# A change to a kernel

A Trainium2 kernel in raw Bass. Each change is traced through the code before it is run; then its result is given, and at the end why.

## The inputs

From the reference program:

~~~python
D_MODEL = 1024
BATCH = 1
SEQ = 256
DEPTH = 2
HEAD_DIM = 64
MIX_WIDTH = D_MODEL
FOX_HEADS = MIX_WIDTH // (2 * HEAD_DIM)
DSA_HEADS = MIX_WIDTH // (2 * HEAD_DIM)
MOBA_HEADS = MIX_WIDTH // HEAD_DIM
FOX_W = FOX_HEADS * HEAD_DIM
DSA_W = DSA_HEADS * HEAD_DIM
MOBA_W = MOBA_HEADS * HEAD_DIM
ROT_DIM = HEAD_DIM // 4
ROPE_THETA = 500000.0
Q_BLOCK = 128
IDX_HEADS = 8
IDX_DIM = 64
DSA_TOPK = 256
MOBA_BLOCK = 256
MOBA_TOPK = 3
MOBA_Q_CHUNK = 64
MEM_TOKENS = 256
MEM_HEADS = 4
MEM_HEAD_DIM = 64
MEM_W = MEM_HEADS * MEM_HEAD_DIM
D_FF = 2816
RMS_EPS = 1e-6
EVEN_SPLITS = (FOX_W, FOX_W, FOX_W, FOX_HEADS,
               DSA_W, DSA_W, DSA_W,
               IDX_HEADS * IDX_DIM, IDX_DIM, IDX_HEADS)
EVEN_IN = sum(EVEN_SPLITS)
EVEN_OFFSETS = tuple(sum(EVEN_SPLITS[:i + 1]) for i in range(len(EVEN_SPLITS) - 1))
kernel_name = 'hybrid_fox_dsa_moba_macaron'
~~~

The reference program's inputs, by name, type and shape:

~~~text
x: float32 [1, 256, 1024]
mem: float32 [1, 256, 1024]
ffn1_norm: float32 [2, 1024]
ffn1_w_in: float32 [2, 1024, 5632]
ffn1_w_out: float32 [2, 2816, 1024]
mix_norm: float32 [2, 1024]
even_w_in: float32 [1, 1024, 3664]
even_b_forget: float32 [1, 8]
fox_q_norm: float32 [1, 64]
fox_k_norm: float32 [1, 64]
dsa_q_norm: float32 [1, 64]
dsa_k_norm: float32 [1, 64]
odd_w_in: float32 [1, 1024, 3072]
moba_q_norm: float32 [1, 64]
moba_k_norm: float32 [1, 64]
mix_w_out: float32 [2, 1024, 1024]
mem_norm_x: float32 [2, 1024]
mem_norm_m: float32 [2, 1024]
mem_wq: float32 [2, 1024, 256]
mem_wkv: float32 [2, 1024, 512]
mem_q_norm: float32 [2, 64]
mem_k_norm: float32 [2, 64]
mem_wo: float32 [2, 256, 1024]
ffn2_norm: float32 [2, 1024]
ffn2_w_in: float32 [2, 1024, 5632]
ffn2_w_out: float32 [2, 2816, 1024]
~~~

## The kernel

This version passes the check below. Parts that the changes do not touch are left out, as marked.

~~~python
from contextlib import ExitStack
import numpy as np
import concourse.bass as bass
from concourse import mybir
ALU = mybir.AluOpType
ACT = mybir.ActivationFunctionType
F32 = mybir.dt.float32
F32R = mybir.dt.float32r
BF16 = mybir.dt.bfloat16
AX = mybir.AxisListType
P = 128
D = 1024
T = 2
SEQ = T * P
KC = D // P
FF = 2816
FJ = FF // P
HD = 64
ROT = HD // 4
HALF = ROT // 2
DEPTH = 2
UNIT = 1024
RAW = 6
AHEAD = 4
ROUND = 12
TOPK = min(256, SEQ // 4)
IDX_HEADS = 8
FOX_HEADS = 8
CUM_LO = HD
CUM_ROWS = CUM_LO + FOX_HEADS
NEG = -1.0e30
TAKEN = -3.0e38
EPS = 1e-6
SMALL = HD + FOX_HEADS + IDX_HEADS
C_ID, C_TRI, C_ONE, C_NEG, C_COS, C_SIN, C_HALF, C_END = 0, 128, 256, 384, 512, 528, 544, 560
HEAD_GAINS = ["fox_q", "fox_k", "dsa_q", "dsa_k", "moba_q", "moba_k", "mem_q0", "mem_k0", "mem_q1", "mem_k1"]
ROTATED = HEAD_GAINS[2:6]
ROW_END = ROT * len(ROTATED) + FOX_HEADS
def ffn_units(l, which):
    order = [("a", 0), ("b", 0)]
    for j in range(1, FJ):
        order += [("a", j), ("b", j), ("o", j - 1)]
    order.append(("o", FJ - 1))
    return [(which + part, l, j) for part, j in order]
def blocks_of(l):
    if l == 0:
        w = FOX_HEADS * HD
        fq, fk, fv, _, dq, dk, dv, iq, _ = np.cumsum([0, w, w, w, FOX_HEADS, w, w, w, IDX_HEADS * HD])
        return [("iq", iq), ("small", None), ("fq", fq), ("fk", fk), ("fv", fv), ("dq", dq), ("dk", dk), ("dv", dv)]
    return [("q0", 0), ("k0", 1024), ("v0", 2048), ("q1", 512), ("k1", 1536), ("v1", 2560)]
def unit_list():
    units, start = [], {}
    def add(name, l, more):
        start[name, l] = len(units)
        units.extend(more)
# ... lines 56 to 67 left out
def build(nc, x, mem, stream, gain_cols, gain_rows, consts, picks, out):
    units, start = unit_list()
    N_UNITS = len(units)
    ctx = ExitStack()
    def sb(name, shape, dt=F32):
        return ctx.enter_context(nc.sbuf_tensor(name, shape, dt))
    def sem(name):
        return ctx.enter_context(nc.semaphore(name))
    raw = sb("raw", [P, RAW, UNIT])
    w_hi = sb("w_hi", [P, AHEAD, UNIT], F32R)
    w_lo = sb("w_lo", [P, AHEAD, UNIT], F32R)
# ... lines 79 to 106 left out
    sel_mask = sb("sel_mask", [P, 384], BF16)
    ctab = sb("ctab", [P, C_END])
    id_bf = sb("id_bf", [P, P], BF16)
    neg_bf = sb("neg_bf", [P, P], BF16)
    gcols = sb("gcols", [P, 10 * KC + len(HEAD_GAINS)])
    rot = sb("rot", [P, len(ROTATED), 4, T, HALF])
    grows = sb("grows", [P, ROW_END])
    tok_ss = sb("tok_ss", [P, T])
    tok_ms = sb("tok_ms", [P, T])
    tok_rs = sb("tok_rs", [P, T])
    mem_ss = sb("mem_ss", [P, T])
    mem_ms = sb("mem_ms", [P, T])
    mem_rs = sb("mem_rs", [P, T])
    head_ss = sb("head_ss", [P, T, 8])
    head_ms = sb("head_ms", [P, T, 8])
    head_rs = sb("head_rs", [P, T, 8])
    row_max = sb("row_max", [P, 2, 4])
    row_sum = sb("row_sum", [P, 2, 4])
    row_inv = sb("row_inv", [P, 2, 4])
    g_act = probs[:, 0, 0].rearrange("p (a s) -> p a s", a=2)
    g_f32 = probs[:, 1, 0].rearrange("p (a s) -> p a s", a=2)
    ab = probs_t[:, :, 0]
    tok_scale = probs_t[:, 0, 1, 0:SEQ]
    diag = probs_t[:, 1, 1, 0:SEQ]
    staged = qk_t[:, 0:8, :].rearrange("p (g a) s -> p g (a s)", g=4).rearrange("p g (c s) -> p g c s", s=P)
    mem_qt = idx_t[:, 0:2, :]
    pick_f32 = v_tok[0:CUM_ROWS].rearrange("p t d -> p (t d)").rearrange("p (n s) -> p n s", n=FOX_HEADS)
    acc = [ctx.enter_context(nc.psum_tensor(f"acc{i}", [P, 512], F32)) for i in range(4)]
    up = [ctx.enter_context(nc.psum_tensor(f"up{i}", [P, 512], F32)) for i in range(2)]
    tr = [ctx.enter_context(nc.psum_tensor(f"tr{i}", [P, 512], F32)) for i in range(2)]
    turned = [bank[:].rearrange("p (c s) -> p c s", s=P) for bank in tr + acc[2:4]]
    def group(ap, g):
        t, c = g // 2, 4 * (g % 2)
        return ap[:, c:c + 4, t * P:(t + 1) * P]
    def group_order(phase):
        return (0, 2, 1, 3) if "ffn" in phase else (0, 1, 2, 3)
    def late_units(phase, l):
        u = start[phase, l]
        if u == 0:
            return list(range(1 - AHEAD, 0))
        return [u - 2, u - 1]
    raw_landed = [sem(f"raw_landed{i}") for i in range(RAW)]
    hi_ready = sem("hi_ready")
    lo_ready = sem("lo_ready")
    unit_used = sem("unit_used")
    x_landed = [sem(f"x_landed{t}") for t in range(T)]
    mem_landed, tables_landed, rows_landed = sem("mem_landed"), sem("tables_landed"), sem("rows_landed")
    picks_landed = sem("picks_landed")
    masks_ready = sem("masks_ready")
    mem_tr, mhi_ready, mlo_ready = sem("mem_tr"), sem("mhi_ready"), sem("mlo_ready")
    ss_act, ms_ready, rs_ready = sem("ss_act"), sem("ms_ready"), sem("rs_ready")
    scaled_act, scaled_dve = sem("scaled_act"), sem("scaled_dve")
    tile_summed = sem("tile_summed")
    norm_tr = sem("norm_tr")
    staged_act, staged_dve = sem("staged_act"), sem("staged_dve")
    thi_ready, tlo_ready = sem("thi_ready"), sem("tlo_ready")
    diag_ready, scale_done, scale_ready = sem("diag_ready"), sem("scale_done"), sem("scale_ready")
    ab_ready = sem("ab_ready")
    silu_done, gate_done = sem("silu_done"), sem("gate_done")
    ghi_done, glo_done = sem("ghi_done"), sem("glo_done")
    h_ready = sem("h_ready")
    tile_done, tile_taken = sem("tile_done"), sem("tile_taken")
    memq_squares = sem("memq_squares")
    hms_ready, hrs_ready = sem("hms_ready"), sem("hrs_ready")
    heads_ready = sem("heads_ready")
    heads_tr, heads_stored = sem("heads_tr"), sem("heads_stored")
    dots_done, relu_done, score_done = sem("dots_done"), sem("relu_done"), sem("score_done")
    abs_ready, ln_ready, log_ready = sem("abs_ready"), sem("ln_ready"), sem("log_ready")
    cum_done, cum_stored = sem("cum_done"), sem("cum_stored")
    sel_ready = sem("sel_ready")
    s_done, max_done, exp_done, prob_done = sem("s_done"), sem("max_done"), sem("exp_done"), sem("prob_done")
    ptr_done, pt_stored, pv_done = sem("ptr_done"), sem("pt_stored"), sem("pv_done")
    ohi_done, olo_done = sem("ohi_done"), sem("olo_done")
    act_chain, dve_chain = sem("act_chain"), sem("dve_chain")
    out_stored = sem("out_stored")
    ident = ctab[:, C_ID:C_ID + P]
    tri_ones = ctab[:, C_TRI:C_ONE + P]
    causal = ctab[:, C_NEG:C_NEG + P]
    cos_t = ctab[:, C_COS:C_COS + 16].rearrange("p (t d) -> p t d", t=T)
    sin_t = ctab[:, C_SIN:C_SIN + 16].rearrange("p (t d) -> p t d", t=T)
    halves = ctab[:, C_HALF:C_HALF + 16].rearrange("p (t n) -> p t n", t=T)
    head_gain = {n: gcols[:, 10 * KC + i:10 * KC + i + 1] for i, n in enumerate(HEAD_GAINS)}
    b_forget = grows[:, ROT * len(ROTATED):ROW_END]
    PROJ = []
    def block(phase, l, first, name, n_units, ncols, **kw):
        b = dict(phase=phase, l=l, first=first, name=name, n_units=n_units, ncols=ncols, i=len(PROJ),
                 nh=0, gain=None, rope=False, scale=False, dst=[], v=None, bank=2 if name == "small" else 0)
        b["q"] = sum(bool(c["nh"]) for c in PROJ)
        b["ready"] = sum(bool(c["nh"]) and c["name"] != "memq" for c in PROJ)
        b.update(kw)
        PROJ.append(b)
# ... lines 198 to 219 left out
    BLOCK = {(b["name"], b["l"]): b for b in PROJ}
    def turn_bank(b, i):
        return 1 if b["name"] == "memq" else i
    def gained(b):
        return sum(bool(c["gain"]) for c in PROJ[:b["i"]])
    for b in PROJ:
        before = [c for c in PROJ[:b["i"]] if c["l"] == b["l"] and c["bank"] == b["bank"]]
        b["before"] = before[-1]["i"] if before and b["name"] != "memq" else None
    NORM = {(name, l): 4 * l + i for l in range(DEPTH) for i, name in enumerate(("ffn1", "proj", "memq", "ffn2"))}
    ROWS_NORM = sorted(NORM, key=NORM.get)
    ROWS_NORM.insert(2, "mem")
    ROWS_NORM = {name: n for n, name in enumerate(ROWS_NORM)}
    def last_of(item):
        return item[0] == "unit" and item[2] == item[1]["n_units"] - 1 and item[1]["name"] != "small"
    FFN = {("ffn1", 0): 0, ("ffn2", 0): 1, ("ffn1", 1): 2, ("ffn2", 1): 3}
    PAIRS, pairs_in = [], {}
    def pairs(kind, l, n, q0, k0, v, o0):
        for i in range(n):
            q, k = (mem_qt[:, i], mem_kt[:, i]) if kind == "mem" else (qk_t[:, q0 + i], qk_t[:, k0 + i])
            pairs_in.setdefault((kind, l), []).append(len(PAIRS))
            PAIRS.append(dict(kind=kind, q=q, k=k, v=v[:, :, P * i:P * (i + 1)], head=2 * i, o=o0 + i,
                              s=acc[0:2] if kind == "mem" and i == 1 else acc[2:4]))
# ... lines 242 to 246 left out
    def qtiles(n):
        return [(0, 0, 256), (1, 256, 256)] if PAIRS[n]["kind"] == "mem" else [(0, 0, 128), (1, 128, 256)]
    def cols(n):
        return 512 if PAIRS[n]["kind"] == "mem" else 384
    def attend(ns, s):
        got = [ns[i] if 0 <= i < len(ns) else None for i in (s, s - 1, s - 2)]
        return ("heads", *got)
    def mixing(l):
        items = []
        def units(name, i, *following):
            b = BLOCK[name, l]
            items.append(("unit", b, i))
            items.extend(following)
# ... lines 260 to 327 left out
    def crossing(l):
        ns = pairs_in["mem", l]
        step = [attend(ns, s) for s in range(4)]
        items = [("unit", BLOCK["memq", l], 0), ("unit", BLOCK["memq", l], 1), ("turn", BLOCK["memkv", l]),
                 ("turn", BLOCK["memq", l]), ("mean", BLOCK["memq", l]), ("scale", BLOCK["memq", l])]
        return items + step + [("out", "memo", l, 0), ("out", "memo", l, 1)]
    def spread(items):
        got, due = [], []
        for item in items:
            got.append(item)
            if item[0] in ("unit", "out"):
                got.extend(due)
                due = []
            if last_of(item) and item[1]["nh"]:
                b = item[1]
                due = ([("mean", b), ("scale", b)] if b["gain"] else []) + ([("rotate", b)] if b["rope"] else [])
                got.append(due.pop(0))
        assert not due
        return got
    ORDER = {("mix", l): mixing(l) for l in range(DEPTH)} | {("cross", l): crossing(l) for l in range(DEPTH)}
    STAGES = [(name, l) for l in range(DEPTH) for name in ("mix", "cross")]
    BEFORE, pv, turns, quarters = {}, 0, 0, 0
    for stage in STAGES:
        for i, item in enumerate(ORDER[stage]):
            BEFORE[stage, i] = dict(pv=pv, turns=turns, quarters=quarters)
            pv += item[0] == "heads" and item[3] is not None
            turns += item[0] == "turn"
            quarters += item[0] == "mem_turn"
    LOOPS, PER = (FJ - 2) // 4, 4
    assert LOOPS * PER == FJ - 2 and 3 * PER == ROUND and ROUND % RAW == 0 and ROUND % AHEAD == 0
    def up_units(u0, j):
        return u0 + 2 if j == 0 else u0 + 3 * j + 1
    blk = ctx.enter_context(nc.Block())
    @blk.sync
    def _(sp):
        def load(u, slot):
            sp.dma_start(raw[:, slot, :], stream[bass.ds(u, 1)].rearrange("a p f -> p (a f)")).then_inc(raw_landed[slot], 16)
        for t in range(T):
            sp.dma_start(h[:, t], x.rearrange("o (t p) d -> p (o t) d", p=P)[:, t]).then_inc(x_landed[t], 16)
        sp.dma_start(ctab[:], consts).then_inc(tables_landed, 16)
        sp.dma_start(gcols[:], gain_cols).then_inc(tables_landed, 16)
        for u in range(RAW):
            load(u, u)
        sp.dma_start(grows[:], gain_rows.broadcast_to([P, ROW_END])).then_inc(rows_landed, 16)
        sp.dma_start(pick_f32, picks.rearrange("p (n s) -> p n s", n=FOX_HEADS)).then_inc(picks_landed, 16)
        sp.dma_start(memh[:], mem.rearrange("o (t p) d -> p (o t) d", p=P)).then_inc(mem_landed, 16)
        with sp.Fori(1, N_UNITS // RAW) as g:
            for slot in range(RAW):
                sp.wait_ge(lo_ready, (g - 1) * RAW + slot + 1)
                load(g * RAW + slot, slot)
        for u in range(N_UNITS // RAW * RAW, N_UNITS):
            sp.wait_ge(lo_ready, u - RAW + 1)
            load(u, u % RAW)
        for t in range(T):
            for c in range(2):
                half = slice(512 * c, 512 * (c + 1))
                sp.wait_ge(h_ready, 4 * (4 * DEPTH - 1) + 2 * t + c + 1)
                sp.dma_start(out.rearrange("o (t p) d -> p (o t) d", p=P)[:, t, half], h[:, t, half]).then_inc(out_stored, 16)
        sp.wait_ge(out_stored, 16 * 2 * T)
    @blk.gpsimd
    def _(pool):
        pool.wait_ge(tables_landed, 32)
        def norm(name):
            pool.wait_ge(ms_ready, ROWS_NORM[name] + 1)
            ms, rs = (mem_ms, mem_rs) if name == "mem" else (tok_ms, tok_rs)
            nc.gpsimd.tensor_tensor(rs[:], ms[:], halves[:, 0, 0:T], ALU.pow).then_inc(rs_ready, 1)
        def heads(b):
            pool.wait_ge(hms_ready, gained(b) + 1)
            n = b["nh"]
            nc.gpsimd.tensor_tensor(head_rs[:, :, 0:n], head_ms[:, :, 0:n], halves[:, :, 0:n],
                                    ALU.pow).then_inc(hrs_ready, 1)
        def stage(name, l):
            for item in ORDER[name, l]:
                if item[0] == "mem_rows":
                    norm("mem")
                if item[0] == "mean":
                    heads(item[1])
        for l in range(DEPTH):
# ... lines 406 to 409 left out
            stage("cross", l)
            norm(("ffn2", l))
    @blk.scalar
    def _(act):
        def hi(u, it=0):
            act.wait_ge(raw_landed[u % RAW], it * (16 * ROUND // RAW) + 16 * (u // RAW + 1))
            if u >= AHEAD:
                act.wait_ge(unit_used, it * ROUND + (u - AHEAD + 1))
            nc.scalar.activation(w_hi[:, u % AHEAD, :], raw[:, u % RAW, :], ACT.Copy).then_inc(hi_ready, 1)
        def ahead(u):
            if u + AHEAD < N_UNITS:
                hi(u + AHEAD)
        def mem_rows():
            n = ROWS_NORM["mem"]
            act.wait_ge(mem_landed, 16)
            nc.scalar.activation(probs[:, 0].rearrange("p e s -> p (e s)"), memh[:, 0, :], ACT.Square,
                                 accum_out=mem_ss[:, 0:1]).then_inc(ss_act, 1)
            act.wait_ge(rs_ready, n + 1)
            nc.scalar.activation(memh[:, 0, :], memh[:, 0, :], ACT.Copy, scale=mem_rs[:, 0:1]).then_inc(scaled_act, 1)
        def norm(phase, l):
            n = NORM[phase, l]
            gains = gcols[:, (n + 2) * KC:(n + 3) * KC]
            def stage_group(g):
                act.wait_ge(norm_tr, 4 * n + g + 1)
                for c in range(4):
                    k = 4 * (g % 2) + c
                    last = nc.scalar.activation(staged[:, g, c], turned[g][:, c], ACT.Copy, scale=gains[:, k:k + 1])
                last.then_inc(staged_act, 1)
            def hi_group(g):
                if g % 2 == 0:
                    act.wait_ge(staged_dve, 2 * n + g // 2 + 1)
                else:
                    act.wait_ge(staged_act, 2 * n + g // 2 + 1)
                nc.scalar.activation(group(t_hi, g), staged[:, g], ACT.Copy).then_inc(thi_ready, 1)
            def square_sums():
                if n == 0:
                    act.wait_ge(x_landed[0], 16)
                else:
                    act.wait_ge(h_ready, 4 * (n - 1) + 2)
                nc.scalar.activation(squares[:].rearrange("p t d -> p (t d)"), h[:, 0, :], ACT.Square,
                                     accum_out=tok_ss[:, 0:1]).then_inc(ss_act, 1)
            stage_group(1)
            if n:
                act.wait_ge(unit_used, start[phase, l])
            order = group_order(phase)
            hi_group(order[0])
            hi_group(order[1])
            if "ffn" in phase:
                hi_group(1)
                stage_group(3)
                hi_group(3)
            else:
                square_sums()
                stage_group(3)
                hi_group(2)
                hi_group(3)
            if "ffn" in phase and n:
                square_sums()
            for u in late_units(phase, l):
                ahead(u)
            if n == 0:
                square_sums()
        def ffn(phase, l):
            f, u0 = FFN[phase, l], start[phase, l]
            def silu(j, it=0):
                act.wait_ge(ab_ready, it * PER + (FJ * f + j + 1))
                nc.scalar.activation(g_act[:, j % 2, :], ab[:, j % 2, 0:SEQ], ACT.Silu).then_inc(silu_done, 1)
            def ghi(j, it=0):
                act.wait_ge(gate_done, it * PER + (FJ * f + j + 1))
                nc.scalar.activation(g_hi[:, j % 2, :], g_f32[:, j % 2, :], ACT.Copy).then_inc(ghi_done, 1)
            ahead(u0)
            ahead(u0 + 1)
            act.wait_ge(scale_done, f + 1)
            nc.scalar.activation(tok_scale, tr[0][:, 0:SEQ], ACT.Copy).then_inc(scale_ready, 1)
            silu(0)
            with act.Fori(0, LOOPS - 1) as it:
                for i in range(PER):
                    u = u0 + 2 + 3 * i
                    ghi(i, it)
                    hi(u + AHEAD, it)
                    hi(u + 1 + AHEAD, it)
                    silu(i + 1, it)
                    hi(u + 2 + AHEAD, it)
            for j in range(FJ - 2 - PER, FJ - 2):
                u = u0 + 2 + 3 * j
                ghi(j)
                ahead(u)
                ahead(u + 1)
                silu(j + 1)
                ahead(u + 2)
            j = FJ - 2
            u = u0 + 2 + 3 * j
            ghi(j)
            ahead(u)
            silu(j + 1)
            ghi(j + 1)
            ahead(u + 1)
# ... lines 507 to 542 left out
        def store(b):
            act.wait_ge(heads_tr, b["q"] + 1)
            for i, dst in enumerate(b["dst"]):
                n = dst.shape[1]
                last = nc.scalar.activation(dst, tr[turn_bank(b, i)][:, 0:n * SEQ].rearrange("p (a s) -> p a s", a=n), ACT.Copy,
                                            scale=head_gain[b["gain"]] if b["gain"] else 1.0)
            last.then_inc(heads_stored, 1)
        def mem_turn(i, l, banks, before):
            act.wait_ge(mem_tr, before + 1)
            if l:
                act.wait_ge(unit_used, start["memkv", l - 1] + 4)
            for c in (2 * i, 2 * i + 1):
                last = nc.scalar.activation(m_hi[:, c, :], banks[i % 2][:, (c % 2) * SEQ:(c % 2 + 1) * SEQ], ACT.Copy,
                                            scale=gcols[:, l * KC + c:l * KC + c + 1])
            last.then_inc(mhi_ready, 1)
        def index(i):
            act.wait_ge(dots_done, i + 1)
            if i >= 2:
                act.wait_ge(score_done, i - 1)
            nc.scalar.activation(relu_d[:, i % 2, :], acc[2 + i % 2][:, 0:384], ACT.Relu,
                                 scale=HD ** -0.5).then_inc(relu_done, 1)
        def output_hi(c):
            act.wait_ge(pv_done, c + 1)
            nc.scalar.activation(o_hi[:, PAIRS[c]["o"], :], tr[c % 2][:, 0:SEQ], ACT.Copy).then_inc(ohi_done, 1)
# ... lines 567 to 579 left out
                            scale=head_rs[:, t, PAIRS[a]["head"] + e:PAIRS[a]["head"] + e + 1] if PAIRS[a]["kind"] == "mem" else 1.0)
                last.then_inc(exp_done, 1)
            if b is not None:
                if b >= 2:
                    act.wait_ge(pv_done, b - 1)
                for e in range(2):
                    act.wait_ge(ptr_done, 2 * b + e + 1)
                    nc.scalar.activation(probs_t[:, b % 2, e, 0:cols(b)], up[e][:, 0:cols(b)], ACT.Copy).then_inc(pt_stored, 1)
            if a is None and c is not None:
                output_hi(c)
        def stage(name, l):
            for n, item in enumerate(ORDER[name, l]):
                kind, *args = item
                if kind == "unit":
                    if last_of(item):
                        take(args[0])
                    if not (last_of(item) and args[0]["name"] == "memq"):
                        ahead(args[0]["first"] + args[1])
                elif kind == "take":
                    take(*args)
                elif kind == "turn":
                    store(*args)
                    if args[0]["name"] == "memq":
                        ahead(args[0]["first"] + 1)
                elif kind == "mem_rows":
                    mem_rows()
                elif kind == "mem_turn":
                    mem_turn(*args, BEFORE[(name, l), n]["quarters"])
                elif kind == "index":
                    index(*args)
                elif kind == "heads":
                    heads(*args)
                elif kind == "out":
                    phase, l, k = args
                    if item not in ORDER[name, l][-2:]:
                        ahead(start[phase, l] + k)
        hi(0)
        norm("ffn1", 0)
        ffn("ffn1", 0)
        for l in range(DEPTH):
            if l:
                norm("ffn1", l)
                ffn("ffn1", l)
            norm("proj", l)
            stage("mix", l)
            norm("memq", l)
            stage("cross", l)
            norm("ffn2", l)
            ffn("ffn2", l)
    @blk.vector
    def _(dve):
        done = [0]
        def then(ins):
            done[0] += 1
            ins.then_inc(dve_chain, 1)
            dve.wait_ge(dve_chain, done[0])
        def lo(u, it=0):
            dve.wait_ge(hi_ready, it * ROUND + (u + 1))
            nc.vector.tensor_tensor(w_lo[:, u % AHEAD, :], raw[:, u % RAW, :], w_hi[:, u % AHEAD, :].bitcast(F32),
                                    ALU.subtract).then_inc(lo_ready, 1)
        def ahead(u):
            if u + AHEAD < N_UNITS:
                lo(u + AHEAD)
        def square_sums(name, src, junk, ss, ms):
            then(nc.vector.scalar_tensor_tensor(junk, src, 1.0, src, ALU.mult, ALU.mult, accum_out=ss[:, 1:2]))
            dve.wait_ge(ss_act, ROWS_NORM[name] + 1)
            nc.vector.tensor_scalar(ms[:], ss[:], 1.0 / D, EPS, ALU.mult, ALU.add).then_inc(ms_ready, 1)
        def mem_rows():
            dve.wait_ge(mem_landed, 16)
            square_sums("mem", memh[:, 1, :], probs[:, 1].rearrange("p e s -> p (e s)"), mem_ss, mem_ms)
            dve.wait_ge(rs_ready, ROWS_NORM["mem"] + 1)
            nc.vector.tensor_scalar(memh[:, 1, :], memh[:, 1, :], mem_rs[:, 1:2], None, ALU.mult).then_inc(scaled_dve, 1)
        def residual(n, upto, scale):
            for t in range(T):
                if t == 0:
                    dve.wait_ge(tile_summed, n)
                else:
                    dve.wait_ge(unit_used, upto)
                for c in range(2):
                    half = h[:, t, 512 * c:512 * (c + 1)]
                    nc.vector.scalar_tensor_tensor(half, acc[2 * t + c][:, :], scale, half, ALU.mult,
                                                   ALU.add).then_inc(h_ready, 1)
        def norm(phase, l):
            n = NORM[phase, l]
            gains = gcols[:, (n + 2) * KC:(n + 3) * KC]
            def stage_group(g):
                dve.wait_ge(norm_tr, 4 * n + g + 1)
                k = 4 * (g % 2)
                nc.vector.tensor_tensor(staged[:, g], turned[g], gains[:, k:k + 4].unsqueeze(2).broadcast_to([P, 4, P]),
                                        ALU.mult).then_inc(staged_dve, 1)
            order = group_order(phase)
            def lo_group(g):
                dve.wait_ge(thi_ready, 4 * n + order.index(g) + 1)
                nc.vector.tensor_tensor(group(t_lo, g), staged[:, g], group(t_hi, g).bitcast(F32),
                                        ALU.subtract).then_inc(tlo_ready, 1)
            def row_sums():
                if n == 0:
                    dve.wait_ge(x_landed[1], 16)
                else:
                    dve.wait_ge(h_ready, 4 * n)
                square_sums((phase, l), h[:, 1, :], heads_raw[:, 1].rearrange("p t d -> p (t d)"), tok_ss, tok_ms)
            stage_group(0)
            if "ffn" in phase:
                stage_group(2)
                for g in order:
                    lo_group(g)
            else:
                lo_group(0)
                stage_group(2)
                lo_group(1)
                row_sums()
                lo_group(2)
                lo_group(3)
            if "ffn" in phase and n:
                row_sums()
            for u in late_units(phase, l):
                ahead(u)
            if n == 0:
                row_sums()
            if "ffn" in phase:
                dve.wait_ge(rs_ready, ROWS_NORM[phase, l] + 1)
                for t in range(T):
                    last = nc.vector.tensor_scalar(diag[:, t * P:(t + 1) * P], ident, tok_rs[:, t:t + 1], None, ALU.mult)
                last.then_inc(diag_ready, 1)
        def ffn(phase, l):
            f, u0 = FFN[phase, l], start[phase, l]
            def over_rms(j, it=0):
                dve.wait_ge(unit_used, it * ROUND + up_units(u0, j))
                nc.vector.tensor_tensor(ab[:, j % 2].rearrange("p (a s) -> p a s", a=2),
                                        up[j % 2][:].rearrange("p (a s) -> p a s", a=2),
                                        tok_scale.unsqueeze(1).broadcast_to([P, 2, SEQ]), ALU.mult).then_inc(ab_ready, 1)
            def gate(j, it=0):
                dve.wait_ge(silu_done, it * PER + (FJ * f + j + 1))
                nc.vector.tensor_tensor(g_f32[:, j % 2, :], ab[:, j % 2, SEQ:2 * SEQ], g_act[:, j % 2, :],
                                        ALU.mult).then_inc(gate_done, 1)
            def glo(j, it=0):
                dve.wait_ge(ghi_done, it * PER + (FJ * f + j + 1))
                nc.vector.tensor_tensor(g_lo[:, j % 2, :], g_f32[:, j % 2, :], g_hi[:, j % 2, :].bitcast(F32),
                                        ALU.subtract).then_inc(glo_done, 1)
            ahead(u0)
            ahead(u0 + 1)
            dve.wait_ge(scale_ready, f + 1)
            over_rms(0)
            gate(0)
            with dve.Fori(0, LOOPS - 1) as it:
                for i in range(PER):
                    u = u0 + 2 + 3 * i
                    glo(i, it)
                    lo(u + AHEAD, it)
                    over_rms(i + 1, it)
                    lo(u + 1 + AHEAD, it)
                    gate(i + 1, it)
                    lo(u + 2 + AHEAD, it)
            for j in range(FJ - 2 - PER, FJ - 2):
                u = u0 + 2 + 3 * j
                glo(j)
                ahead(u)
                over_rms(j + 1)
                ahead(u + 1)
                gate(j + 1)
                ahead(u + 2)
            j = FJ - 2
            u = u0 + 2 + 3 * j
            glo(j)
            ahead(u)
            over_rms(j + 1)
            gate(j + 1)
            glo(j + 1)
            ahead(u + 1)
            residual(NORM[phase, l] + 1, u + 4, 0.5)
        def heads_of(b, taken=False):
            if taken:
                dve.wait_ge(tile_taken, T * (b["i"] + 1))
            return heads_raw[:, b["q"] % 2, :, 0:b["nh"] * HD].rearrange("p t (n d) -> p t n d", n=b["nh"])
        def mean(b):
            if b["name"] == "memq":
                dve.wait_ge(memq_squares, T * (b["l"] + 1))
            else:
                dve.wait_ge(tile_taken, T * (b["i"] + 1))
            n = b["nh"]
            sq = squares[:, :, 0:n * HD].rearrange("p t (n d) -> p t n d", n=n)
            then(nc.vector.tensor_reduce(head_ss[:, :, 0:n], sq, AX.X, ALU.add))
            nc.vector.tensor_scalar(head_ms[:, :, 0:n], head_ss[:, :, 0:n], 1.0 / HD, EPS, ALU.mult,
                                    ALU.add).then_inc(hms_ready, 1)
        def query_scale(b):
            dve.wait_ge(hrs_ready, gained(b) + 1)
            rs = head_rs[:, :, 0:b["nh"]]
            then(nc.vector.tensor_scalar(rs, rs, HD ** -0.5, None, ALU.mult))
# ... lines 768 to 778 left out
        def rotation_tables():
            for i, name in enumerate(ROTATED):
                for half in range(2):
                    row = grows[:, ROT * i + HALF * half:ROT * i + HALF * (half + 1)]
                    row = row.unsqueeze(1).broadcast_to([P, T, HALF])
                    for k, table in enumerate((cos_t, sin_t)):
                        last = nc.vector.tensor_tensor(rot[:, i, 2 * half + k], table, row, ALU.mult)
            then(last)
        def rotate(b):
# ... lines 788 to 812 left out
        def cumulated():
            dve.wait_ge(cum_done, 1)
            sums, lo_rows = up[0][0:FOX_HEADS, 0:SEQ], slice(CUM_LO, CUM_ROWS)
            then(nc.vector.tensor_copy(cum[0:FOX_HEADS], sums))
            nc.vector.tensor_tensor(cum[lo_rows], sums, cum[0:FOX_HEADS].bitcast(F32), ALU.subtract)
            then(nc.vector.tensor_scalar(neg_cum[0:FOX_HEADS], sums, -1.0, None, ALU.mult))
            nc.vector.scalar_tensor_tensor(neg_cum[lo_rows], sums, -1.0, neg_cum[0:FOX_HEADS].bitcast(F32), ALU.mult,
                                           ALU.subtract).then_inc(cum_stored, 1)
        def masks():
            nc.vector.tensor_copy(id_bf[:], ident)
            nc.vector.tensor_copy(neg_bf[:], causal)
            then(nc.vector.memset(cum[:].bitcast(F32), 0.0))
            then(nc.vector.memset(neg_cum[:].bitcast(F32), 0.0))
            dve.wait_ge(picks_landed, 16)
            nc.vector.tensor_copy(pick[:], pick_f32).then_inc(masks_ready, 1)
        def mem_turn(i, l, banks, before):
            dve.wait_ge(mhi_ready, before + 1)
            for c in (2 * i, 2 * i + 1):
                last = nc.vector.scalar_tensor_tensor(
                    m_lo[:, c, :], banks[i % 2][:, (c % 2) * SEQ:(c % 2 + 1) * SEQ], gcols[:, l * KC + c:l * KC + c + 1],
                    m_hi[:, c, :].bitcast(F32), ALU.mult, ALU.subtract)
            last.then_inc(mlo_ready, 1)
# ... lines 835 to 850 left out
        def select(r):
            tiles = (score[:, 0:128], score[:, 128:384])
            nc.vector.max(top8[:, 0, :], tiles[0])
            then(nc.vector.max(top8[:, 1, :], tiles[1]))
            for t in range(T):
                last = nc.vector.match_replace(tiles[t], top8[:, t, :], tiles[t], TAKEN)
            then(last)
            if r == TOPK // 8 - 1:
                nc.vector.tensor_scalar(sel_mask[:], score[:], TAKEN, NEG, ALU.not_equal, ALU.mult).then_inc(sel_ready, 1)
        def maxima(a):
            if a >= 2:
                dve.wait_ge(exp_done, a - 1)
            for e in range(2):
                dve.wait_ge(s_done, 2 * a + e + 1)
                s = PAIRS[a]["s"][e]
                if PAIRS[a]["kind"] == "mem":
                    m = row_max[:, a % 2, 2 * e:2 * e + 2]
                    then(nc.vector.tensor_reduce(m, s[:].rearrange("p (t k) -> p t k", t=T), AX.X, ALU.max, negate=True))
                    last = nc.vector.tensor_tensor(m, m, head_rs[:, :, PAIRS[a]["head"] + e], ALU.mult)
                else:
                    for t, c0, w in qtiles(a):
                        last = nc.vector.tensor_reduce(row_max[:, a % 2, 2 * e + t:2 * e + t + 1],
                                                       s[:, c0:c0 + w], AX.X, ALU.max, negate=True)
                last.then_inc(max_done, 1)
        def output_lo(c):
            dve.wait_ge(ohi_done, c + 1)
            o = PAIRS[c]["o"]
            nc.vector.tensor_tensor(o_lo[:, o, :], tr[c % 2][:, 0:SEQ], o_hi[:, o, :].bitcast(F32),
                                    ALU.subtract).then_inc(olo_done, 1)
        def normalise(a):
            dve.wait_ge(exp_done, a + 1)
            then(nc.vector.reciprocal(row_inv[:, a % 2, :], row_sum[:, a % 2, :]))
            for e in range(2):
                for t, c0, w in qtiles(a):
                    p = probs[:, a % 2, e, c0:c0 + w]
                    last = nc.vector.tensor_scalar(p, p, row_inv[:, a % 2, 2 * e + t:2 * e + t + 1], None, ALU.mult)
            last.then_inc(prob_done, 1)
        def stage(name, l):
            waiting = None
            for n, item in enumerate(ORDER[name, l]):
                kind, *args = item
                if kind in ("unit", "out") and waiting is not None:
                    normalise(waiting)
                    waiting = None
                if kind == "unit":
                    if last_of(item) and args[0]["gain"]:
                        mean(args[0])
                    ahead(args[0]["first"] + args[1])
                elif kind == "take":
                    rotate(*args)
                    forget_gates()
                elif kind == "scale":
                    if args[0]["name"] == "memq":
                        query_scale(*args)
                    else:
                        scale(*args)
                elif kind == "rotate":
                    rotate(*args)
                elif kind == "mem_rows":
                    mem_rows()
                    masks()
                    dve.wait_ge(rows_landed, 16)
                    rotation_tables()
                elif kind == "mem_turn":
                    mem_turn(*args, BEFORE[(name, l), n]["quarters"])
                elif kind == "cum":
                    cumulated()
                elif kind == "index":
                    index(*args)
                elif kind == "select":
                    select(*args)
                elif kind == "heads":
                    a, b, c = args
                    if a is not None:
                        maxima(a)
                    if a is not None and c is not None:
                        output_lo(c)
                    if b is not None and waiting == b:
                        normalise(b)
                    if a is None and c is not None:
                        output_lo(c)
                    waiting = a
                elif kind == "out":
                    phase, l, k = args
                    if item not in ORDER[name, l][-2:]:
                        ahead(start[phase, l] + k)
        lo(0)
        norm("ffn1", 0)
        ffn("ffn1", 0)
        for l in range(DEPTH):
            if l:
                norm("ffn1", l)
                ffn("ffn1", l)
            norm("proj", l)
            stage("mix", l)
            residual(NORM["memq", l], start["mixout", l] + KC, 1.0)
            norm("memq", l)
            stage("cross", l)
            residual(NORM["ffn2", l], start["memo", l] + 2, 1.0)
            norm("ffn2", l)
            ffn("ffn2", l)
    @blk.tensor
    def _(pe):
        mm = nc.tensor.matmul
        def split(u, it=0):
            pe.wait_ge(lo_ready, it * ROUND + (u + 1))
            return w_hi[:, u % AHEAD, :], w_lo[:, u % AHEAD, :]
        def products(dst, s_hi, s_lo, m_hi, m_lo, start, stop):
            mm(dst, s_hi, m_hi, start=start, stop=False)
            mm(dst, s_hi, m_lo, start=False, stop=False)
            return mm(dst, s_lo, m_hi, start=False, stop=stop)
        def norm(phase, l):
            n = NORM[phase, l]
            if n == 0:
                pe.wait_ge(tables_landed, 32)
            for g in range(4):
                t = g // 2
                if n == 0:
                    pe.wait_ge(x_landed[t], 16)
                else:
                    pe.wait_ge(h_ready, 4 * (n - 1) + g + 1)
                for c in range(4):
                    k = 4 * (g % 2) + c
                    last = nc.tensor.transpose(turned[g][:, c], h[:, t, k * P:(k + 1) * P], ident)
                last.then_inc(norm_tr, 1)
        def scale_rows(f):
            pe.wait_ge(diag_ready, f + 1)
            mm(tr[0][:, 0:SEQ], tri_ones[:, P:2 * P], diag, start=True, stop=True).then_inc(scale_done, 1)
        def down(u, s_hi, s_lo, first, final, it=0, after_mix=None):
            hi, lo = split(u, it)
            for t in (0, 1) if after_mix is None else (1, 0):
                if after_mix is not None and t == 1:
                    pe.wait_ge(exp_done, pairs_in["mem", after_mix][0])
                elif after_mix is not None:
                    pe.wait_ge(tile_taken, T * (BLOCK["memkv", after_mix]["i"] + 1))
                a, b = s_hi[:, t * P:(t + 1) * P], s_lo[:, t * P:(t + 1) * P]
                for c in range(2):
                    mm(acc[2 * t + c][:, :], a, hi[:, 512 * c:512 * (c + 1)], start=first, stop=False)
                for c in range(2):
                    mm(acc[2 * t + c][:, :], a, lo[:, 512 * c:512 * (c + 1)], start=False, stop=False)
                for c in range(2):
                    last = mm(acc[2 * t + c][:, :], b, hi[:, 512 * c:512 * (c + 1)], start=False, stop=final)
                if final and t == 0:
                    last.then_inc(tile_summed, 1)
            last.then_inc(unit_used, 1)
        def ffn(phase, l):
            f, u0, n = FFN[phase, l], start[phase, l], NORM[phase, l]
            def chunk(j, u, it=0):
                if j >= 2:
                    pe.wait_ge(ab_ready, it * PER + (FJ * f + j - 1))
                for half in range(2):
                    hi, lo = split(u + half, it)
                    dst = up[j % 2][:, half * SEQ:(half + 1) * SEQ]
                    for k in range(KC):
                        if j == 0 and half == 0 and k % 4 == 0:
                            pe.wait_ge(tlo_ready, 4 * n + 2 + k // 2)
                        last = products(dst, hi[:, k * P:(k + 1) * P], lo[:, k * P:(k + 1) * P], t_hi[:, k, :],
                                        t_lo[:, k, :], k == 0, k == KC - 1)
                    last.then_inc(unit_used, 1)
                if j == 0:
                    scale_rows(f)
            def out_of(j, u, it=0, first=False, final=False):
                pe.wait_ge(glo_done, it * PER + (FJ * f + j + 1))
                down(u, g_hi[:, j % 2, :], g_lo[:, j % 2, :], first, final, it)
            chunk(0, u0)
            for i in range(PER):
                u = u0 + 2 + 3 * i
                chunk(i + 1, u)
                out_of(i, u + 2, first=i == 0)
            with pe.Fori(1, LOOPS) as it:
                for i in range(PER):
                    u = u0 + 2 + 3 * i
                    pe.wait_ge(ab_ready, it * PER + (FJ * f + i))
                    chunk_in_loop(i + 1, u, it, f)
                    out_of(i, u + 2, it)
            j = FJ - 2
            u = u0 + 2 + 3 * j
            chunk(j + 1, u)
            out_of(j, u + 2)
            out_of(j + 1, u + 3, final=True)
        def chunk_in_loop(j, u, it, f):
            for half in range(2):
                hi, lo = split(u + half, it)
                dst = up[j % 2][:, half * SEQ:(half + 1) * SEQ]
                for k in range(KC):
                    last = products(dst, hi[:, k * P:(k + 1) * P], lo[:, k * P:(k + 1) * P], t_hi[:, k, :],
                                    t_lo[:, k, :], k == 0, k == KC - 1)
                last.then_inc(unit_used, 1)
# ... lines 1039 to 1048 left out
                pe.wait_ge(tile_taken, T * b["before"] + t + 1)
# ... lines 1050 to 1058 left out
        def block_unit(b, i):
            if b["name"] not in ("iq", "q0", "memq") or i >= 2:
                for t in range(T):
                    tile_unit(b, i, t)
            elif i == 0:
                for t in range(T):
                    tile_unit(b, 0, t)
                    tile_unit(b, 1, t)
# ... lines 1067 to 1093 left out
        def cumulate():
            pe.wait_ge(log_ready, 1)
            pe.wait_ge(mlo_ready, 4)
            dst = up[0][0:FOX_HEADS, :]
            mm(dst[:, 0:SEQ], forget[:, 5, 0], tri_ones, start=True, stop=False)
            mm(dst[:, P:SEQ], forget[:, 5, 1], tri_ones[:, 0:P], start=False, stop=True).then_inc(cum_done, 1)
        def index(i):
            if i == 0:
                pe.wait_ge(heads_stored, BLOCK["small", 0]["q"] + 1)
                pe.wait_ge(tile_taken, T * (BLOCK["small", 0]["i"] + 1))
            if i >= 2:
                pe.wait_ge(relu_done, i - 1)
            e = slice(HD * (i % 2), HD * (i % 2 + 1))
            for t, c0, w in ((0, 0, 128), (1, 128, 256)):
                last = mm(acc[2 + i % 2][:, c0:c0 + w], idx_t[e, i // 2, t * P:(t + 1) * P], idx_t[e, 4, 0:w],
                          start=True, stop=True)
            last.then_inc(dots_done, 1)
        def scores(a, before):
            pair, kind = PAIRS[a], PAIRS[a]["kind"]
            pe.wait_ge(heads_stored, before["turns"])
            if a and pair["s"][0] is acc[2]:
                pe.wait_ge(exp_done, a)
            if a == 0:
                pe.wait_ge(relu_done, IDX_HEADS)
                pe.wait_ge(masks_ready, 1)
            if kind == "dsa":
                pe.wait_ge(sel_ready, 1)
            if kind == "fox":
                pe.wait_ge(cum_stored, 1)
            for t, c0, w in qtiles(a):
                for e in range(2):
                    rows = slice(HD * e, HD * (e + 1))
                    last = mm(pair["s"][e][:, c0:c0 + w], pair["q"][rows, t * P:(t + 1) * P], pair["k"][rows, 0:w],
                              start=True, stop=kind == "mem")
                    if kind == "mem" and t == T - 1:
                        last.then_inc(s_done, 1)
                if kind == "mem":
                    continue
                for e in range(2):
                    s = pair["s"][e]
                    dst, diagonal = s[:, c0:c0 + w], s[:, c0 + w - P:c0 + w]
                    if kind == "fox":
                        mine = pair["head"] + e
                        mm(dst, cum[:, t * P:(t + 1) * P], pick[:, mine, 0:w], start=False, stop=False)
                        mm(dst, pick[:, mine, 0:P], neg_cum[:, 0:w], start=False, stop=False)
                    if kind == "dsa":
                        mm(dst, id_bf[:], sel_mask[:, c0:c0 + w], start=False, stop=False)
                    last = mm(diagonal, id_bf[:], neg_bf[:], start=False, stop=True)
                    if t == T - 1:
                        last.then_inc(s_done, 1)
        def turn_probs(b, before):
            pe.wait_ge(prob_done, b + 1)
            if PAIRS[b]["kind"] == "mem":
                pe.wait_ge(mlo_ready, before["quarters"])
            if b:
                pe.wait_ge(pt_stored, 2 * b)
            turns = [(0, 0), (128, 128), (256, 256)]
            if PAIRS[b]["kind"] == "mem":
                turns = [(0, 0), (256, 128), (128, 256), (384, 384)]
            for e in range(2):
                for src, dst in turns:
                    last = nc.tensor.transpose(up[e][:, dst:dst + P], probs[:, b % 2, e, src:src + P], ident)
                last.then_inc(ptr_done, 1)
        def outputs(c, before):
            pe.wait_ge(tile_taken, T * (values_of(c) + 1))
            pe.wait_ge(heads_stored, before["turns"])
            if c >= 2:
                pe.wait_ge(olo_done, c - 1)
            v, late = PAIRS[c]["v"], SEQ - (cols(c) - SEQ)
            for e in range(2):
                pe.wait_ge(pt_stored, 2 * c + e + 1)
                rows = slice(HD * e, HD * (e + 1))
                mm(tr[c % 2][rows, 0:SEQ], v[:, 0, rows], probs_t[:, c % 2, e, 0:SEQ], start=True, stop=False)
                last = mm(tr[c % 2][rows, late:SEQ], v[:, 1, rows], probs_t[:, c % 2, e, SEQ:cols(c)],
                          start=False, stop=True)
            last.then_inc(pv_done, 1)
        def heads(a, b, c, before):
            if a is not None:
                scores(a, before)
                if c is not None:
                    outputs(c, before)
            if b is not None:
                turn_probs(b, before)
            if a is None and c is not None:
                outputs(c, before)
        def values_of(c):
            kind, o = PAIRS[c]["kind"], PAIRS[c]["o"]
            l = 0 if c < pairs_in["moba", 1][0] else 1
            name = {"dsa": "dv", "fox": "fv", "mem": "memkv", "moba": "v0" if o < 4 else "v1"}[kind]
            return BLOCK[name, l]["i"]
        def out_unit(phase, l, k):
            first = pairs_in[("fox" if l == 0 else "moba") if phase == "mixout" else "mem", l][0]
            pe.wait_ge(olo_done, first + k + 1)
            down(start[phase, l] + k, o_hi[:, k, :], o_lo[:, k, :], k == 0,
                 k == (KC if phase == "mixout" else 2) - 1, after_mix=l if k == 0 and phase == "mixout" else None)
        def stage(name, l):
            for n, item in enumerate(ORDER[name, l]):
                kind, *args = item
                before = BEFORE[(name, l), n]
                if kind == "unit":
                    block_unit(*args)
                elif kind == "turn":
                    turn(*args, before)
                elif kind == "mem_turn":
                    mem_turn(*args, before["quarters"])
                elif kind == "cum":
                    cumulate()
                elif kind == "index":
                    index(*args)
                elif kind == "heads":
                    heads(*args, before)
                elif kind == "out":
                    out_unit(*args)
# ... lines 1207 to 1216 left out
def lay_out(a):
    def rows(w):
        return w.reshape(KC, P, -1).transpose(1, 0, 2)
    def ffn(which, l):
        w_in, w_out = a[which + "_w_in"][l], a[which + "_w_out"][l]
        up = w_in.reshape(KC, P, 2, FJ, P).transpose(2, 3, 1, 0, 4).reshape(2, FJ, P, UNIT)
        down = w_out.reshape(FJ, P, UNIT)
        return {which + "a": up[0], which + "b": up[1], which + "o": down}
    made = {}
    for l in range(DEPTH):
        for which in ("ffn1", "ffn2"):
# ... lines 1228 to 1253 left out
    for name in HEAD_GAINS:
# ... lines 1255 to 1257 left out
        head_cols.append(np.concatenate([g, g])[:, None])
    gain_cols = np.concatenate([g.reshape(KC, P).transpose(1, 0) for g in norms] + head_cols, axis=1)
    gain_rows = np.concatenate([heads[name][0:ROT] for name in ROTATED] + [a["even_b_forget"][0]])[None]
    f32 = np.float32
# ... lines 1262 to 1264 left out
    ang = (pos[:, None] * inv[None, :]).astype(f32)
    consts = np.zeros((P, C_END), f32)
    consts[:, C_ID:C_ID + P] = np.eye(P)
    consts[:, C_TRI:C_TRI + P] = i[:, None] <= i[None, :]
    consts[:, C_ONE:C_ONE + P] = 1.0
    consts[:, C_NEG:C_NEG + P] = np.where(i[None, :] > i[:, None], NEG, 0.0)
    consts[:, C_COS:C_COS + 16] = np.cos(ang).reshape(T, P, 8).transpose(1, 0, 2).reshape(P, 16)
    consts[:, C_SIN:C_SIN + 16] = np.sin(ang).reshape(T, P, 8).transpose(1, 0, 2).reshape(P, 16)
    consts[:, C_HALF:] = -0.5
    picks = np.zeros((CUM_ROWS, FOX_HEADS, SEQ), f32)
    for i in range(FOX_HEADS):
        picks[[i, CUM_LO + i], i] = 1.0
    return {"x": a["x"], "mem": a["mem"], "stream": stream, "gain_cols": gain_cols, "gain_rows": gain_rows,
            "consts": consts, "picks": picks.reshape(CUM_ROWS, -1)}
def kernel(**inputs):
    import numpy as _np
# ... lines 1281 to 1286 left out
    for name, v in lay_out(a).items():
        v = _np.ascontiguousarray(v)
        arrays[f"in_{name}_dram"] = v
        args.append(nc.dram_tensor(f"in_{name}_dram", v.shape, _mybir.dt.from_np(v.dtype), kind="ExternalInput").ap())
    args.append(nc.dram_tensor("out_0_dram", (1, SEQ, D), F32, kind="ExternalOutput").ap())
# ... lines 1292 to 1295 left out
~~~

## The check

Each version is built for the chip and then run in the instruction-level simulator with its race detector on. The run must end, and the outputs must be finite and agree with the reference within bounds. A version can fail by a data race, a semaphore race, a deadlock, NaN or inf, wrong values, a read of memory that it has not written, or a refusal by the build. The simulator fills memory that was never written with NaN and refuses most reads of bytes that still belong to an earlier tile.

## Change 1, to the kernel above

~~~diff
--- before.py
+++ after.py
@@ -149,7 +149,7 @@
     hi_ready = sem("hi_ready")
     lo_ready = sem("lo_ready")
     unit_used = sem("unit_used")
-    x_landed = [sem(f"x_landed{t}") for t in range(T)]
+    x_landed = [sem(f"x_landed{g}") for g in range(2 * T)]
     mem_landed, tables_landed, rows_landed = sem("mem_landed"), sem("tables_landed"), sem("rows_landed")
     picks_landed = sem("picks_landed")
     masks_ready = sem("masks_ready")
@@ -363,10 +363,12 @@
         def load(u, slot):
             sp.dma_start(raw[:, slot, :], stream[bass.ds(u, 1)].rearrange("a p f -> p (a f)")).then_inc(raw_landed[slot], 16)
         for t in range(T):
-            sp.dma_start(h[:, t], x.rearrange("o (t p) d -> p (o t) d", p=P)[:, t]).then_inc(x_landed[t], 16)
-        sp.dma_start(ctab[:], consts).then_inc(tables_landed, 16)
-        sp.dma_start(gcols[:], gain_cols).then_inc(tables_landed, 16)
-        for u in range(RAW):
+            for c in range(2):
+                half = slice(512 * c, 512 * (c + 1))
+                sp.dma_start(h[:, t, half], x.rearrange("o (t p) d -> p (o t) d", p=P)[:, t, half]).then_inc(x_landed[2 * t + c], 16)
+            if t == 0:
+                load(0, 0)
+        for u in range(1, RAW):
             load(u, u)
         sp.dma_start(grows[:], gain_rows.broadcast_to([P, ROW_END])).then_inc(rows_landed, 16)
         sp.dma_start(pick_f32, picks.rearrange("p (n s) -> p n s", n=FOX_HEADS)).then_inc(picks_landed, 16)
@@ -444,6 +446,7 @@
             def square_sums():
                 if n == 0:
                     act.wait_ge(x_landed[0], 16)
+                    act.wait_ge(x_landed[1], 16)
                 else:
                     act.wait_ge(h_ready, 4 * (n - 1) + 2)
                 nc.scalar.activation(squares[:].rearrange("p t d -> p (t d)"), h[:, 0, :], ACT.Square,
@@ -613,6 +616,8 @@
                     phase, l, k = args
                     if item not in ORDER[name, l][-2:]:
                         ahead(start[phase, l] + k)
+        act.dma_start(ctab[:], consts).then_inc(tables_landed, 16)
+        act.dma_start(gcols[:], gain_cols).then_inc(tables_landed, 16)
         hi(0)
         norm("ffn1", 0)
         ffn("ffn1", 0)
@@ -674,7 +679,8 @@
                                         ALU.subtract).then_inc(tlo_ready, 1)
             def row_sums():
                 if n == 0:
-                    dve.wait_ge(x_landed[1], 16)
+                    dve.wait_ge(x_landed[2], 16)
+                    dve.wait_ge(x_landed[3], 16)
                 else:
                     dve.wait_ge(h_ready, 4 * n)
                 square_sums((phase, l), h[:, 1, :], heads_raw[:, 1].rearrange("p t d -> p (t d)"), tok_ss, tok_ms)
@@ -884,7 +890,7 @@
                 for t, c0, w in qtiles(a):
                     p = probs[:, a % 2, e, c0:c0 + w]
                     last = nc.vector.tensor_scalar(p, p, row_inv[:, a % 2, 2 * e + t:2 * e + t + 1], None, ALU.mult)
-            last.then_inc(prob_done, 1)
+                last.then_inc(prob_done, 1)
         def stage(name, l):
             waiting = None
             for n, item in enumerate(ORDER[name, l]):
@@ -966,7 +972,7 @@
             for g in range(4):
                 t = g // 2
                 if n == 0:
-                    pe.wait_ge(x_landed[t], 16)
+                    pe.wait_ge(x_landed[g], 16)
                 else:
                     pe.wait_ge(h_ready, 4 * (n - 1) + g + 1)
                 for c in range(4):
@@ -1142,7 +1148,6 @@
                     if t == T - 1:
                         last.then_inc(s_done, 1)
         def turn_probs(b, before):
-            pe.wait_ge(prob_done, b + 1)
             if PAIRS[b]["kind"] == "mem":
                 pe.wait_ge(mlo_ready, before["quarters"])
             if b:
@@ -1151,6 +1156,7 @@
             if PAIRS[b]["kind"] == "mem":
                 turns = [(0, 0), (256, 128), (128, 256), (384, 384)]
             for e in range(2):
+                pe.wait_ge(prob_done, 2 * b + e + 1)
                 for src, dst in turns:
                     last = nc.tensor.transpose(up[e][:, dst:dst + P], probs[:, b % 2, e, src:src + P], ident)
                 last.then_inc(ptr_done, 1)
~~~

### Trace

1. The hunks in order.
 - `x_landed` grows from 2 to 4 semaphores.
 - SP loads `h` in four halves and puts `load(0, 0)` after tile 0. The `ctab` and `gcols` loads leave SP, and the later loop is `range(1, RAW)`.
 - ACT `square_sums` gains a wait on `x_landed[1]`.
 - ACT issues the `ctab` and `gcols` loads before `hi(0)`.
 - DVE `row_sums` waits on `x_landed[2]` and `[3]`.
 - `normalise` moves `last.then_inc(prob_done, 1)` inside `for e`.
 - PE `norm` waits on `x_landed[g]`.
 - `turn_probs` drops `prob_done >= b + 1` and gains `prob_done >= 2 * b + e + 1` inside `for e`.

2. The `h` halves. (t,c) = (0,0), (0,1), (1,0), (1,1) fill `h[:, t, 0:512]` or `h[:, t, 512:1024]` and raise `x_landed[0..3]` by 16 each. Both sides are [128, 512]; the output store slices `h` and its DRAM view identically, so the access form is established. Each semaphore belongs to one DMA. The Trainium skill's DMA page says only the full 16 means all data landed, and every wait asks for 16.

3. PE readers. For g = 0, t = 0 and k = 0..3, so columns 0..511, under `x_landed[0]`. For g = 1, k = 4..7, columns 512..1023, under `x_landed[1]`. For g = 2, t = 1 and k = 0..3, under `x_landed[2]`. For g = 3, k = 4..7, under `x_landed[3]`. Each transpose reads exactly the half whose semaphore was awaited.

4. The other first readers of `h`. ACT squares `h[:, 0, :]`, all 1024 columns, after `[0]` and `[1]`. DVE squares `h[:, 1, :]` after `[2]` and `[3]`. Could the first `residual` overwrite tile 0 on DVE before its load or readers are finished? DVE itself never waits on `x_landed[0]` or `[1]`. However, `stage_group(2)` waits `norm_tr >= 3`, which PE reaches only after its waits on `[0]`, `[1]` and `[2]`, and `square_sums` waits `ss_act >= 1`, raised by ACT's read of tile 0. Both loads and that read are therefore ordered before the write. PE's last read of tile 1 precedes the matmuls behind the `unit_used` wait.

5. Weight loads. Units issued are 0, then 1..5, each once, into slots 0..5 with `raw_landed[u]` reaching 16. The loop starts at g = 1 with unit 6 into slot 0 after `lo_ready >= 1`, meaning DVE has finished reading slot 0. ACT's `hi(6)` expects 16 * 2 = 32 on `raw_landed[0]`. The counts are unaltered, and moving unit 0 earlier meets no previous owner of slot 0.

6. Tables from ACT. The skill's DMA page lists ACT as an HWDGE issuer, and these are plain fp32 copies into SBUF. Two DMAs share `tables_landed`; could 32 be met with one incomplete? Each contributes 16 and the total is 32, so 32 needs both. No wait for 16 is printed.

7. Who reads `ctab` and `gcols` first? Pool waits for 32 at its start. PE waits for 32 before using `ident`. ACT reads `gcols` in `stage_group(1)` after `norm_tr >= 2`, and DVE in `stage_group(0)` after `norm_tr >= 1`; both follow PE's table wait. ACT's own `hi(0)` reads only `raw`. A cycle is excluded because the two DMAs stand ahead of every ACT wait, so PE's wait for 32 does not need ACT to progress past `hi(0)`.

8. `prob_done` counts. Every `normalise` now adds two. For pair 0, e = 0 gives 1 and e = 1 gives 2; PE asks for 1 and 2. For pair 5 it gives 11 and 12; PE asks for 2*5+0+1 = 11 and 12. For a last pair N-1 it gives 2N-1 and 2N, again equal. The printed `normalise` calls use `b` or `waiting`, and `waiting = None` prevents a repeat after a unit item. No other wait on `prob_done` is printed, though part of ACT's `heads` is left out.

9. Does count 2b+1 cover all of e = 0's probabilities? For a 384-column pair, `qtiles` gives columns 0..127 then 128..383; for mem, 0..255 then 256..511. The increment sits on the second write. The skill's PSUM page calls the VectorE queue strict FIFO, and the increment fires on that instruction's completion, after the first one. PE reads only `probs[:, b % 2, 0, ...]` then. DVE is meanwhile changing `probs[:, b % 2, 1, ...]`, different bytes. The e = 1 transposes await 2b+2.

10. What else did the removed wait guard? At b = 0 there is no `pt_stored` wait, so the banks `up[0]` and `up[1]` need another wait to follow earlier DVE reads such as `cumulated` or `over_rms`. The first PE write to `up[0]` still stands behind count 1, raised by a DVE instruction queued after those reads; `up[1]` stands behind count 2. For b > 0, `pt_stored >= 2 * b` remains ahead of both transposes, covering ACT's copies of the earlier pairs' probabilities from both banks. For mem, `mlo_ready` also remains ahead.

11. Does the early e = 0 path create a PSUM conflict? The remaining e = 1 `normalise` instructions have only SBUF operands, so they cannot collide with PE on `up[0]`. ACT may copy `up[0]` after `ptr_done >= 2 * b + 1` while PE writes `up[1]`, a different bank. `outputs` still waits for each `pt_stored` count. `probs_t` at parity b % 2 is protected by `pv_done >= b - 1`.

12. Could the early chain release a reused softmax buffer? `row_inv` is used only on DVE, where the `dve_chain` waits in `normalise` order its reads and its reuse. ACT's wait before rewriting `probs` and `row_sum` is in the left-out part of `heads`, so its exact count cannot be traced. The final `ptr_done` count 2b+2 still implies `prob_done >= 2b+2`, and therefore both halves are normalised. `normalise` needs only `exp_done`, so its wait forms no new cycle with PE.

13. Weighing. The riskiest new access is PE transposing e = 0 while DVE scales e = 1; `pe.wait_ge(prob_done, 2 * b + e + 1)` paired with the per-e increment closes it. Split loads and relocated tables have matching waits. The remaining doubt is an unseen consumer of `prob_done` or `x_landed`. A pass is expected.

Verdict before the run: it passes the check (chance of passing: 92 in 100).

### Result

The version passed the check.

## Why change 1 passed

A near version failed with a semaphore race:

~~~text
SemaphoreRace: PE (I-3555) waits for semaphore $109 x_landed0 >= 16, which can be met by SP (I-52) (incremented it to 16) and also by SP (I-53) (incremented it to 32): on hardware the wait may pass after either.
~~~

From that version to this one:

~~~diff
--- before.py
+++ after.py
@@ -150,5 +150,5 @@
     lo_ready = sem("lo_ready")
     unit_used = sem("unit_used")
-    x_landed = [sem(f"x_landed{t}") for t in range(T)]
+    x_landed = [sem(f"x_landed{g}") for g in range(2 * T)]
     mem_landed, tables_landed, rows_landed = sem("mem_landed"), sem("tables_landed"), sem("rows_landed")
     picks_landed = sem("picks_landed")
@@ -366,5 +366,5 @@
             for c in range(2):
                 half = slice(512 * c, 512 * (c + 1))
-                sp.dma_start(h[:, t, half], x.rearrange("o (t p) d -> p (o t) d", p=P)[:, t, half]).then_inc(x_landed[t], 16)
+                sp.dma_start(h[:, t, half], x.rearrange("o (t p) d -> p (o t) d", p=P)[:, t, half]).then_inc(x_landed[2 * t + c], 16)
             if t == 0:
                 load(0, 0)
@@ -446,5 +446,6 @@
             def square_sums():
                 if n == 0:
-                    act.wait_ge(x_landed[0], 32)
+                    act.wait_ge(x_landed[0], 16)
+                    act.wait_ge(x_landed[1], 16)
                 else:
                     act.wait_ge(h_ready, 4 * (n - 1) + 2)
@@ -679,5 +680,6 @@
             def row_sums():
                 if n == 0:
-                    dve.wait_ge(x_landed[1], 32)
+                    dve.wait_ge(x_landed[2], 16)
+                    dve.wait_ge(x_landed[3], 16)
                 else:
                     dve.wait_ge(h_ready, 4 * n)
@@ -971,5 +973,5 @@
                 t = g // 2
                 if n == 0:
-                    pe.wait_ge(x_landed[t], 16 * (g % 2 + 1))
+                    pe.wait_ge(x_landed[g], 16)
                 else:
                     pe.wait_ge(h_ready, 4 * (n - 1) + g + 1)
~~~

The easiest break is PE's first transposes, which start once half of tile 0 of `h` has arrived. The line that keeps this right is `.then_inc(x_landed[2 * t + c], 16)`: each half has its own semaphore, and `pe.wait_ge(x_landed[g], 16)` can be met by one DMA only. Group g reads exactly that half: g = 0 reads columns 0..511 of tile 0, and g = 1 reads 512..1023.

In the near version both halves of a tile used `x_landed[t]`, and PE waited for `16 * (g % 2 + 1)`. The message names the wait for 16 and two SP increments that can meet it, I-52 (to 16) and I-53 (to 32). The rule comes from the message. The Trainium skill's DMA page gives the mechanism: up to 16 engines each add 1 as their own share lands, so parts of two DMAs in flight can sum to 16 with neither complete. The waits for 32 on ACT and DVE needed both DMAs in full. `tables_landed` stays shared by two DMAs for the same reason: its printed waits ask for 32.

The `prob_done` change holds by count. `normalise` adds two per pair, PE asks for `2 * b + e + 1`, and at the first count DVE is still scaling only the other `e` slice.

The trace in hindsight. The forecast was right. Steps 2 and 3 decided it: one semaphore per half, each matched to the columns that PE reads. Step 6 applied the same test to `tables_landed`, where 16 + 16 = 32 and only 32 is awaited. Steps 8 and 9 recount correctly: pair 5 gives 11 and 12, and the increment for `e` follows both of its writes. Step 12 leaned on ACT's left-out part of `heads`, and step 13 kept a doubt about an unseen consumer of `prob_done` or `x_landed`. The pass settles both for the simulator; a run on the chip is not run.

To carry over. When one load is split into several DMAs so that a consumer can start on the first part, check that no wait for a partial total sits on a semaphore which a further DMA also raises, ordered neither after the wait nor after the increments that the wait counts; a wait for the full total of them is safe.
